# A change to a kernel

A Trainium2 kernel in Tile for eight cores. Each change is traced through the code before it is run; then its result is given, and at the end why.

## The inputs

From the reference program:

~~~python
D_MODEL = 1024
BATCH = 1
SEQ = 512
DEPTH = 1
CHUNK = 64
N_MIXERS = 2
N_GDN_LAYERS = (DEPTH + N_MIXERS - 1) // N_MIXERS
N_SB_LAYERS = DEPTH // N_MIXERS
GDN_HEAD_DIM = 128
GDN_QK_HEADS = D_MODEL // GDN_HEAD_DIM
GDN_V_HEADS = 2 * GDN_QK_HEADS
GDN_KEY_DIM = GDN_QK_HEADS * GDN_HEAD_DIM
GDN_VAL_DIM = GDN_V_HEADS * GDN_HEAD_DIM
GDN_CONV_DIM = 2 * GDN_KEY_DIM + GDN_VAL_DIM
GDN_IN_DIM = GDN_CONV_DIM + GDN_VAL_DIM + 2 * GDN_V_HEADS
CONV_WIDTH = 4
SB_HEAD_DIM = 64
SB_HEADS = D_MODEL // SB_HEAD_DIM
Q_BLOCK = 128
FFN_HIDDEN = -(-(8 * D_MODEL) // (3 * 256)) * 256
EPS = 1e-6
kernel_name = "hybrid_gdn_stickbreaking_trunk"
_drawn_inputs = setup_float32
def setup_float32(seed: int = 0) -> dict:
    key = jax.random.key(0)
    ks = jax.random.split(key, 20)
    nrm = jax.random.normal
    f32 = jnp.float32
    x = nrm(ks[0], (BATCH, SEQ, D_MODEL), f32)
    gdn_w_in = nrm(ks[1], (N_GDN_LAYERS, D_MODEL, GDN_IN_DIM), f32) * D_MODEL ** -0.5
    gdn_conv_w = nrm(ks[2], (N_GDN_LAYERS, GDN_CONV_DIM, CONV_WIDTH), f32) * CONV_WIDTH ** -0.5
    gdn_a_log = jnp.log(jax.random.uniform(ks[3], (N_GDN_LAYERS, GDN_V_HEADS), f32, 1.0, 16.0))
    dt = jnp.exp(jax.random.uniform(ks[4], (N_GDN_LAYERS, GDN_V_HEADS), f32,
                                    math.log(1e-3), math.log(1e-1)))
    gdn_dt_bias = dt + jnp.log(-jnp.expm1(-dt))
    gdn_norm_w = 1.0 + 0.02 * nrm(ks[5], (N_GDN_LAYERS, GDN_HEAD_DIM), f32)
    gdn_w_out = nrm(ks[6], (N_GDN_LAYERS, GDN_VAL_DIM, D_MODEL), f32) * GDN_VAL_DIM ** -0.5
    sb_w_qkv = nrm(ks[7], (N_SB_LAYERS, D_MODEL, 3 * D_MODEL), f32) * D_MODEL ** -0.5
    sb_w_o = nrm(ks[8], (N_SB_LAYERS, D_MODEL, D_MODEL), f32) * D_MODEL ** -0.5
    mix_norm_w = 1.0 + 0.02 * nrm(ks[9], (DEPTH, D_MODEL), f32)
    ffn_norm_w = 1.0 + 0.02 * nrm(ks[10], (DEPTH, D_MODEL), f32)
    ffn_w_gate = nrm(ks[11], (DEPTH, D_MODEL, FFN_HIDDEN), f32) * D_MODEL ** -0.5
    ffn_w_up = nrm(ks[12], (DEPTH, D_MODEL, FFN_HIDDEN), f32) * D_MODEL ** -0.5
    ffn_w_down = nrm(ks[13], (DEPTH, FFN_HIDDEN, D_MODEL), f32) * FFN_HIDDEN ** -0.5
    final_norm_w = 1.0 + 0.02 * nrm(ks[14], (D_MODEL,), f32)
    return {"x": x, "gdn_w_in": gdn_w_in, "gdn_conv_w": gdn_conv_w, "gdn_a_log": gdn_a_log,
            "gdn_dt_bias": gdn_dt_bias, "gdn_norm_w": gdn_norm_w, "gdn_w_out": gdn_w_out,
            "sb_w_qkv": sb_w_qkv, "sb_w_o": sb_w_o, "mix_norm_w": mix_norm_w,
            "ffn_norm_w": ffn_norm_w, "ffn_w_gate": ffn_w_gate, "ffn_w_up": ffn_w_up,
            "ffn_w_down": ffn_w_down, "final_norm_w": final_norm_w}
def setup_float32(seed=0):
    import zlib
    import numpy as np
    out = dict(_drawn_inputs(seed))
    spreads = {}
    factors = {'gdn_norm_w': 4.45, 'mix_norm_w': 2.993, 'ffn_norm_w': 4.415, 'final_norm_w': 2.871}
    for name, (base, spread) in spreads.items():
        noise = np.random.default_rng([zlib.crc32(name.encode()), seed]).standard_normal(out[name].shape)
        drawn = base * np.exp(spread * noise) if base else spread * noise
        out[name] = __import__('jax').numpy.asarray(drawn.astype(out[name].dtype))
    for name, factor in factors.items():
        out[name] = (out[name] * factor).astype(out[name].dtype)
    return out
def setup_inputs():
    return {k: jnp.asarray(v).astype(jnp.bfloat16) for k, v in setup_float32(0).items()}
~~~

## The kernel

This version passes the check below. Parts that the changes do not touch are left out, as marked.

~~~python
from concourse import mybir, masks
import concourse.bass as bass
from concourse.kernels.custom_comms import mesh
AF = mybir.ActivationFunctionType
ALU = mybir.AluOpType
BF = mybir.dt.bfloat16
F32 = mybir.dt.float32
G8 = [list(range(8))]
EPS = 1e-6
ALL = ("core_a", "core_b", "hbm")
def input_shard_spec():
    return {
        "ffn_w_gate": (None, None, ALL),
        "ffn_w_up": (None, None, ALL),
        "ffn_w_down": (None, ALL, None),
    }
def bc(ap, axis, n):
    a = ap.unsqueeze(axis)
    shp = list(a.shape)
    shp[axis] = n
    return a.broadcast_to(shp)
def kernel(tc, ins, outs):
    nc = tc.nc
    V, S, P, T = nc.vector, nc.scalar, nc.gpsimd, nc.tensor
    x = ins["x"][0]
    w_in = ins["gdn_w_in"][0].rearrange("(k p) n -> p k n", p=128)
    with tc.sbuf_pool(name="sb", bufs=1) as sb, tc.psum_pool(name="ps", bufs=8) as pp:
        def tl(shape, dt, name, tag=None):
            if tag:
                return sb.tile(shape, dt, name=name, tag=tag)
            return sb.tile(shape, dt, name=name)
        def bank(name, dt=F32, shape=None, tag="t"):
            return pp.tile(shape or [128, 512], dt, name=name, tag=tag, bufs={"t": 4, "f": 3, "s": 1}[tag])
        xt = [tl([128, 1024], BF, f"xt{n}", f"xt{n}") for n in range(4)]
        nrm = tl([17, 128], BF, "nrm")
        mxn = tl([8, 128], BF, "mxn")
        nc.sync.dma_start(xt[0][:], x[0:128, :])
        nc.sync.dma_start(mxn[:], ins["mix_norm_w"][0].rearrange("(k p) -> k p", p=128))
        for n in range(1, 4):
            nc.scalar.dma_start(xt[n][:], x[n * 128 : (n + 1) * 128, :])
        pid = nc.sync.partition_id()
        wk = tl([128, 8, 128], BF, "wk", "wk")
        wq = tl([128, 8, 128], BF, "wq", "wq")
        wv = tl([128, 8, 256], BF, "wv", "wv")
        wz = tl([128, 8, 256], BF, "wz", "wz")
        wba = tl([128, 8, 4], BF, "wba")
        cw = tl([128, 4, 4], BF, "cw")
        dt_b = tl([128, 2], BF, "dt_b")
        al_b = tl([128, 2], BF, "al_b")
        cv = ins["gdn_conv_w"][0]
        nc.sync.dma_start(wk[:], w_in[:, :, bass.ds(pid * 128 + 1024, 128)])
        nc.sync.dma_start(cw[:, 1, :], cv[bass.ds(pid * 128 + 1024, 128), :])
        nc.sync.dma_start(wba[:, :, 0:2], w_in[:, :, bass.ds(pid * 2 + 6144, 2)])
        nc.sync.dma_start(wba[:, :, 2:4], w_in[:, :, bass.ds(pid * 2 + 6160, 2)])
        nc.sync.dma_start(dt_b[:], ins["gdn_dt_bias"][0:1, bass.ds(pid * 2, 2)].partition_broadcast(128))
        nc.sync.dma_start(al_b[:], ins["gdn_a_log"][0:1, bass.ds(pid * 2, 2)].partition_broadcast(128))
        nc.sync.dma_start(wq[:], w_in[:, :, bass.ds(pid * 128, 128)])
        nc.sync.dma_start(cw[:, 0, :], cv[bass.ds(pid * 128, 128), :])
        nc.sync.dma_start(wv[:], w_in[:, :, bass.ds(pid * 256 + 2048, 256)])
        nc.sync.dma_start(cw[:, 2:4, :], cv[bass.ds(pid * 256 + 2048, 256), :].rearrange("(v p) j -> p v j", p=128))
        nc.sync.dma_start(wz[:], w_in[:, :, bass.ds(pid * 256 + 4096, 256)])
        nc.sync.dma_start(nrm[0:8, :], ins["ffn_norm_w"][0].rearrange("(k p) -> k p", p=128))
        nc.sync.dma_start(nrm[8:16, :], ins["final_norm_w"].rearrange("(k p) -> k p", p=128))
        nc.sync.dma_start(nrm[16:17, :], ins["gdn_norm_w"][0:1, :])
        xo = tl([64, 1024], BF, "xo")
        nc.sync.dma_start(xo[:], x[bass.ds(pid * 64, 64), :])
        wo = tl([128, 16, 1024], BF, "wo")
        for i in range(4):
# ... lines 69 to 72 left out
        nc.sync.dma_start(wg[:], ins["ffn_w_gate"][0].rearrange("(k p) n -> p k n", p=128))
        nc.sync.dma_start(wu[:], ins["ffn_w_up"][0].rearrange("(k p) n -> p k n", p=128))
        nc.sync.dma_start(wd[:, 0:2, :], ins["ffn_w_down"][0, 0:256, :].rearrange("(k p) n -> p k n", p=128))
        nc.sync.dma_start(wd[0:96, 2, :], ins["ffn_w_down"][0, 256:352, :])
        HS = [slice(0, 64), slice(64, 128)]
        E = mybir.EngineType
        v42 = lambda t: t.rearrange("p (n h) -> p n h", h=2)
        idb = tl([128, 128], BF, "idb")
        id32 = tl([128, 128], F32, "id32")
        mhalf = tl([128, 8], F32, "mhalf")
        U32 = tl([128, 128], F32, "U32")
        Ub = tl([128, 128], BF, "Ub")
        BD32 = tl([128, 128], F32, "BD32")
        Lb = tl([128, 128], BF, "Lb")
        half32 = tl([128, 2, 128], F32, "half32")
        mi = tl([128, 64], BF, "mi")
        ms = tl([128, 64], BF, "ms")
        U64 = tl([128, 64], BF, "U64")
        L64 = tl([128, 64], BF, "L64")
        ones = tl([128, 128], BF, "ones")
        warm = tl([128, 512], BF, "warm")
        nw = tl([128, 28], F32, "nw")
        hT = tl([128, 8, 512], BF, "hT", "big0")
        ssx = tl([128, 4], F32, "ssx")
        rx = tl([128, 4], F32, "rx")
        dg = tl([128, 4, 4, 128], BF, "dg")
        pj = tl([128, 4, 515], BF, "pj")
        rb = tl([128, 512], F32, "rb")
        psm = bank("psm", tag="s")
        pba = psm[:, 0:16].rearrange("p (n c) -> p n c", c=4)
        pst = psm[:, 32:64]
        def mkdg(eng, g):
            eng.tensor_tensor(dg[:, g], bc(idb[:], 1, 4), bc(cw[:, g, :], 2, 128), ALU.mult)
        def proj(gi, w, tag="f"):
            p = bank("pproj", tag=tag)
            for k in range(8):
                T.matmul(p[:], w[:, k, :], hT[:, k, :], start=(k == 0), stop=(k == 7))
            V.tensor_tensor(pj[:, gi, 3:515], p[:], rb[:], ALU.mult)
        def dummy(n):
            for _ in range(n):
                T.matmul(pwarm[:], warm[:, 0:128], warm[:], start=True, stop=True)
        b16 = tl([128, 128], BF, "b16")
        b32 = tl([128, 128], BF, "b32")
        def blockdiag(b, n):
            nb_ = 128 // n
            P.memset(b[:], 1.0)
            v = b[:].rearrange("p (a f) -> p a f", f=n)
            P.affine_select(out=v, in_=v, compare_op=ALU.is_ge, fill=0.0, base=0, pattern=[[-n, nb_], [0, n]], channel_multiplier=1)
            P.affine_select(out=v, in_=v, compare_op=ALU.is_ge, fill=0.0, base=n - 1, pattern=[[n, nb_], [0, n]], channel_multiplier=-1)
        with tc.manual_schedule(engines={E.PE, E.Activation, E.DVE, E.Pool}):
            S.preload_act_table_set("natural_log_exp_and_others")
            rxh = tl([128, 4], BF, "rxh")
            rxl = tl([128, 4], BF, "rxl")
            pwarm = bank("pwarm", tag="f")
            V.memset(warm[:], 0.0)
            V.memset(pj[:, :, 0:3], 0.0)
            masks.make_identity(nc, idb[:])
            P.memset(mhalf[:], -0.5)
            masks.make_identity(nc, id32[:])
            P.memset(U32[:], 1.0)
            P.affine_select(out=U32[:], in_=U32[:], compare_op=ALU.is_ge, fill=0.0, base=0, pattern=[[1, 128]], channel_multiplier=-1)
            P.memset(U32[0:64, 64:128], 0.0)
            P.tensor_copy(Ub[:], U32[:])
            P.memset(BD32[:], 0.0)
            P.memset(BD32[0:64, 0:64], 1.0)
            P.memset(BD32[64:128, 64:128], 1.0)
            P.memset(ones[:], 1.0)
            dummy(5)
            pnw = bank("pnw", BF, [128, 28], "f")
            T.transpose(pnw[:, 20:28], mxn[:], idb[0:8, 0:8])
            V.tensor_copy(nw[:, 20:28], pnw[:, 20:28])
            pt = {}
            for hf in range(2):
                for kk in range(2):
                    pt[hf, kk] = bank(f"pt{hf}{kk}", BF, [128, 4, 256])
            def xtr(n):
                for k in range(8):
                    T.transpose(pt[n // 2, k // 4][:, k % 4, (n % 2) * 128 : (n % 2) * 128 + 128], xt[n][:, k * 128 : (k + 1) * 128], idb[:])
            def xsq(n):
                junk = sb.tile([128, 1024], BF, name="junk", bufs=1)
                S.activation(junk[:], xt[n][:], AF.Square, scale=1.0 / 32, accum_out=ssx[:, n : n + 1])
            def xr(n):
                P.tensor_scalar(ssx[:, n : n + 1], ssx[:, n : n + 1], EPS, None, ALU.add)
                P.tensor_tensor(rx[:, n : n + 1], ssx[:, n : n + 1], mhalf[:, 0:1], ALU.pow)
            def xev(eng, hf, k):
                cs = slice(hf * 256, hf * 256 + 256)
                src = pt[hf, k // 4][:, k % 4, :]
                if eng is S:
                    S.activation(hT[:, k, cs], src, AF.Copy, scale=nw[:, 20 + k : 21 + k])
                else:
                    V.tensor_scalar(hT[:, k, cs], src, nw[:, 20 + k : 21 + k], None, ALU.mult)
            xtr(0)
            xtr(1)
            xsq(0)
            xr(0)
            P.tensor_tensor(Lb[:], BD32[:], U32[:], ALU.subtract)
            P.memset(mi[:], 0.0)
            P.memset(ms[:], 0.0)
            P.memset(half32[:], 0.0)
            P.memset(half32[0:64, 0, :], 1.0)
            P.memset(half32[64:128, 1, :], 1.0)
            for k in range(8):
                xev(V, 0, k)
            xsq(1)
            xr(1)
            for hs in HS:
                P.affine_select(out=mi[hs], in_=mi[hs], compare_op=ALU.is_ge, fill=-30000.0, base=0, pattern=[[1, 64]], channel_multiplier=-1)
            xtr(2)
            xtr(3)
            xsq(2)
            xr(2)
            dummy(2)
            for k in range(4):
                xev(V, 1, k)
            V.tensor_copy(rxh[:, 0:3], rx[:, 0:3])
            V.tensor_tensor(rxl[:, 0:3], rx[:, 0:3], rxh[:, 0:3], ALU.subtract)
            xsq(3)
            xr(3)
            for hs in HS:
                P.affine_select(out=ms[hs], in_=ms[hs], compare_op=ALU.is_gt, fill=-30000.0, base=0, pattern=[[-1, 64]], channel_multiplier=1)
            for hs in HS:
                P.tensor_copy(L64[hs], Lb[hs, hs])
                P.tensor_copy(U64[hs], Ub[hs, hs])
            for k in range(4, 8):
                xev(S, 1, k)
            V.tensor_copy(rxh[:, 3:4], rx[:, 3:4])
            V.tensor_tensor(rxl[:, 3:4], rx[:, 3:4], rxh[:, 3:4], ALU.subtract)
            mkdg(V, 1)
            pk_ = bank("pprojk", tag="f")
            prb = bank("prb", tag="f")
            def kproj(hf):
                cs = slice(hf * 256, hf * 256 + 256)
                for k in range(8):
                    T.matmul(pk_[:, cs], wk[:, k, :], hT[:, k, cs], start=(k == 0), stop=(k == 7))
            def baproj(hf):
                for n in (2 * hf, 2 * hf + 1):
                    for k in range(8):
                        T.matmul(pba[:, n, :], hT[:, k, n * 128 : (n + 1) * 128], wba[:, k, :], start=(k == 0), stop=(k == 7))
            def rbmm(ns):
                for n in ns:
                    T.matmul(prb[:, n * 128 : (n + 1) * 128], rxh[:, n : n + 1].broadcast_to([128, 128]), idb[:], start=True, stop=False)
                    T.matmul(prb[:, n * 128 : (n + 1) * 128], rxl[:, n : n + 1].broadcast_to([128, 128]), idb[:], start=False, stop=True)
            kproj(0)
            rbmm((0, 1, 2))
            baproj(0)
            kproj(1)
            baproj(1)
            rbmm((3,))
            u = tl([128, 2, 4, 2], F32, "u")
            V.tensor_tensor(u[:, 0], pba[:, :, 2:4], bc(rx[:], 2, 2), ALU.mult)
            V.scalar_tensor_tensor(u[:, 1], pba[:, :, 0:2], -1.0, bc(rx[:], 2, 2), ALU.mult, ALU.mult)
            V.tensor_tensor(u[:, 0], u[:, 0], bc(dt_b[:], 1, 4), ALU.add)
            uf = u[:].rearrange("p a n h -> p (a n h)")
            ua = tl([128, 16], F32, "ua")
# ... lines 227 to 234 left out
            S.activation(ua[:], ua[:], AF.Ln, bias=1.0)
            S.preload_act_table_set("exp_and_others")
            sp = tl([128, 16], F32, "sp")
            V.scalar_tensor_tensor(sp[:], uf, 0.0, ua[:], ALU.max, ALU.add)
            g = tl([128, 8], F32, "g")
            gb = tl([128, 8], BF, "gb")
            V.scalar_tensor_tensor(v42(gb[:]), v42(sp[:, 0:8]), -1.0, bc(eA[:], 1, 4), ALU.mult, ALU.mult)
            V.scalar_tensor_tensor(v42(g[:]), v42(sp[:, 0:8]), -1.0, bc(eA[:], 1, 4), ALU.mult, ALU.mult)
            gL = tl([128, 8, 64], BF, "gL")
            gU = tl([128, 8, 64], BF, "gU")
            st = tl([128, 7, 8], F32, "st")
            V.tensor_scalar(st[:, 5], sp[:, 8:16], -1.0, None, ALU.mult)
            V.tensor_tensor(gL[:], bc(L64[:], 1, 8), bc(gb[:], 2, 64), ALU.mult)
            blockdiag(b16, 16)
            blockdiag(b32, 32)
            P.tensor_tensor(gU[:], bc(U64[:], 1, 8), bc(gb[:], 2, 64), ALU.mult)
            pck = bank("pck")
            kth = tl([128, 512], F32, "kth")
            kT = tl([128, 512], BF, "kT")
            sqk = tl([128, 512], BF, "sqk")
            c0, c1 = slice(0, 256), slice(256, 512)
            bq = bank("pq")
            for k in range(4):
                T.matmul(bq[:], wq[:, k, :], hT[:, k, :], start=(k == 0), stop=False)
            for hf in range(2):
                cs = slice(hf * 256, hf * 256 + 256)
                for j in range(4):
                    T.matmul(pck[:, cs], dg[:, 1, j, :], pj[:, 1, hf * 256 + j : hf * 256 + j + 256], start=(j == 0), stop=(j == 3))
            pEs = bank("pEs", F32, [128, 8, 64])
            T.matmul(pEs[:], idb[:], bc(ms[:], 1, 8), start=True, stop=False)
            pEi = bank("pEi", F32, [128, 8, 64])
            T.matmul(pEi[:], idb[:], bc(mi[:], 1, 8), start=True, stop=False)
            for k in range(4, 6):
                T.matmul(bq[:], wq[:, k, :], hT[:, k, :], start=False, stop=False)
            T.matmul(pEs[:], Ub[:], gL[:], start=False, stop=True)
            for k in range(6, 8):
                T.matmul(bq[:], wq[:, k, :], hT[:, k, :], start=False, stop=(k == 7))
            ex = tl([128, 7, 8], F32, "ex")
            Es = tl([128, 8, 64], BF, "Es")
            Es2 = tl([128, 4, 2, 64], BF, "Es2")
            nb = tl([128, 8], F32, "nb")
            nbb = tl([128, 8], BF, "nbb")
            pKK = bank("pKK", F32, [128, 4, 64], "f")
            psk = psm[:, 96:100]
            rk2 = tl([128, 4], F32, "rk2")
            rk = tl([128, 4], F32, "rk")
            Ns = [tl([128, 4, 64], BF, f"N{i}") for i in range(2)]
            S.activation(nb[:], st[:, 5], AF.Exp)
            S.activation(kth[:, c0], pck[:, c0], AF.Tanh, scale=0.5)
            S.activation(kth[:, c1], pck[:, c1], AF.Tanh, scale=0.5)
            S.activation(Es[:], pEs[:], AF.Exp)
            V.tensor_scalar(nbb[:], nb[:], -1.0, None, ALU.mult)
            V.scalar_tensor_tensor(kT[:, c0], kth[:, c0], 1.0, pck[:, c0], ALU.add, ALU.mult)
            V.scalar_tensor_tensor(kT[:, c1], kth[:, c1], 1.0, pck[:, c1], ALU.add, ALU.mult)
            V.tensor_tensor(sqk[:, c0], kT[:, c0], kT[:, c0], ALU.mult)
            S.activation(sqk[:, c1], kT[:, c1], AF.Square)
            bv = [bank("pv0", tag="f"), None]
            def vproj(h, ks):
                for k in ks:
                    T.matmul(bv[h][:], wv[:, k, 128 * h : 128 * h + 128], hT[:, k, :], start=(k == 0), stop=(k == 7))
            for n in range(4):
                for c in range(2):
                    ks = kT[:, n * 128 + c * 64 : n * 128 + c * 64 + 64]
                    T.matmul(pKK[HS[c], n, :], ks, ks, start=True, stop=True)
            for n in range(4):
                T.matmul(psk[:, n : n + 1], sqk[:, n * 128 : (n + 1) * 128], ones[:, 0:1], start=True, stop=True)
            pkr = bank("pkr", BF, [128, 4, 128])
            for n in range(4):
                T.transpose(pkr[:, n, :], kT[:, n * 128 : (n + 1) * 128], idb[:])
            T.matmul(pst[:, 0:8], U32[:], g[:], start=True, stop=True)
            T.matmul(pst[:, 8:16], BD32[:], g[:], start=True, stop=True)
            T.matmul(pst[:, 16:24], half32[:, 0, :], g[:], start=True, stop=True)
            T.matmul(pst[:, 24:32], half32[:, 1, :], g[:], start=True, stop=True)
            T.matmul(pEi[:], Lb[:], gU[:], start=False, stop=True)
            vproj(0, range(0, 4))
            V.tensor_tensor(Es2[:, 0:2].rearrange("p n h j -> p (n h) j"), Es[:, 0:4], bc(nbb[:, 0:4], 2, 64), ALU.mult)
            V.tensor_scalar(rk2[:], psk[:], 4 * EPS, None, ALU.add)
            V.reciprocal(rk2[:], rk2[:])
            def mkN(i):
                for n in (2 * i, 2 * i + 1):
                    V.scalar_tensor_tensor(Ns[i][:, 2 * (n % 2) : 2 * (n % 2) + 2, :], bc(pKK[:, n, :], 1, 2), rk2[:, n : n + 1], Es2[:, n], ALU.mult, ALU.mult)
            mkN(0)
            V.tensor_tensor(Es2[:, 2:4].rearrange("p n h j -> p (n h) j"), Es[:, 4:8], bc(nbb[:, 4:8], 2, 64), ALU.mult)
            mkN(1)
            Ei = tl([128, 4, 2, 64], BF, "Ei")
            kr = tl([128, 4, 128], BF, "kr")
# ... lines 321 to 323 left out
            m64 = tl([128, 64], BF, "m64")
            exb = tl([128, 7, 8], BF, "exb")
            nbg = tl([128, 8], BF, "nbg")
            qraw = tl([128, 512], F32, "qraw")
            S.activation(qraw[:], bq[:], AF.Copy)
            S.activation(Ei[:].rearrange("p n h j -> p (n h) j"), pEi[:], AF.Exp)
            mplus = tl([128, 4], F32, "mplus")
            P.memset(mplus[:], 0.5)
            for hs in HS:
                P.tensor_copy(m16[hs], b16[hs, hs])
                P.tensor_copy(id64[hs], idb[hs, hs])
                P.tensor_tensor(m32[hs], b32[hs, hs], b16[hs, hs], ALU.subtract)
                P.tensor_tensor(m64[hs], ones[hs, hs], b32[hs, hs], ALU.subtract)
            mkdg(P, 0)
            def e_small():
                V.tensor_copy(st[:, 0:4, :].rearrange("p a b -> p (a b)"), pst[:, 0:32])
                V.tensor_tensor(st[:, 6], st[:, 0], st[:, 5], ALU.add)
                V.tensor_tensor(st[:, 4], st[:, 1], st[:, 0], ALU.subtract)
                S.activation(ex[:].rearrange("p a b -> p (a b)"), st[:].rearrange("p a b -> p (a b)"), AF.Exp)
                S.preload_act_table_set("silu_and_others")
                V.tensor_copy(exb[:].rearrange("p a b -> p (a b)"), ex[:].rearrange("p a b -> p (a b)"))
                V.scalar_tensor_tensor(v42(nbg[:]), v42(ex[:, 6]), -1.0, bc(rk2[:], 2, 2), ALU.mult, ALU.mult)
            def mm(out, lhsT, rhs, start=True, stop=True):
                for m in range(4):
                    for c in range(2):
                        T.matmul(out[HS[c], m, :], lhsT[HS[c], m, :], rhs[HS[c], m, :], start=start, stop=(start or m == 3))
            def pb(name, dt=F32):
                return bank(name, dt, [128, 4, 64])
            D = [dict(N=Ns[i]) for i in range(2)]
            kd = tl([128, 8, 128], BF, "kd")
            kbn = tl([128, 8, 128], BF, "kbn")
            def tstep(name, f, eng, add=None):
                def run():
                    ps_ = []
# ... lines 358 to 373 left out
            def first():
                ps_ = []
                for i in range(2):
# ... lines 377 to 384 left out
                    V.tensor_tensor(d["N16"][:], Ns[i][:], bc(m16[:], 1, 4), ALU.mult)
                    V.tensor_tensor(d["N16T"][:], pNT[:], bc(m16[:], 1, 4), ALU.mult)
                for i in range(2):
                    S.activation(D[i]["NT"][:], ps_[i][:], AF.Copy)
                for i in range(2):
                    d = D[i]
                    V.tensor_tensor(d["T1"][:], d["N16"][:], bc(id64[:], 1, 4), ALU.add)
                P.tensor_tensor(pj[:, 0, 3:515], qraw[:], rb[:], ALU.mult)
                for i in range(2):
                    P.tensor_tensor(D[i]["B32T"][:], D[i]["NT"][:], bc(m32[:], 1, 4), ALU.mult)
            def pool2():
                mkdg(P, 2)
                P.tensor_tensor(pj[:, 2, 3:515], vraw[0][:], rb[:], ALU.mult)
                mkdg(P, 3)
            def pool3():
                for i in range(2):
                    P.tensor_tensor(D[i]["B64T"][:], D[i]["NT"][:], bc(m64[:], 1, 4), ALU.mult)
                P.tensor_tensor(rk[:], rk2[:], mplus[:], ALU.pow)
                P.tensor_tensor(pj[:, 3, 3:515], vraw[1][:], rb[:], ALU.mult)
            def e_kd(m):
                S.activation(kd[:, m, :], kr[:, m // 2, :], AF.Copy, scale=ex[:, 4, m : m + 1])
            W1 = tl([128, 8, 128], BF, "W1")
            W2 = tl([128, 8, 64], BF, "W2")
            GT = tl([128, 8, 128], BF, "GT")
            BT = tl([128, 8, 64], BF, "BT")
            def mmw(p, lhsT, rhs, i, start=True):
                for m in range(4):
                    for c in range(2):
                        T.matmul(p[HS[c], m, :], lhsT[HS[c], m, :], rhs[HS[c], 4 * i + m, :], start=start, stop=(start or m == 3))
            def w1(i):
                p = bank("pW1", F32, [128, 4, 128])
                mmw(p, D[i]["T5"], kd, i)
                S.activation(W1[:, 4 * i : 4 * i + 2, :], p[:, 0:2], AF.Copy)
                V.tensor_copy(W1[:, 4 * i + 2 : 4 * i + 4, :], p[:, 2:4])
            def w2(i):
                p = pb("pW2")
                mmw(p, D[i]["T5"], ATf, i)
                S.activation(W2[:, 4 * i : 4 * i + 4, :], p[:], AF.Copy)
            def gt(i):
                p = bank("pGT", F32, [128, 4, 128])
                T.matmul(p[:], idb[:], W1[:, 4 * i : 4 * i + 4, :], start=True, stop=False)
                mmw(p, D[i]["X2"], W1, i, start=False)
                S.activation(GT[:, 4 * i : 4 * i + 2, :], p[:, 0:2], AF.Copy)
                V.tensor_copy(GT[:, 4 * i + 2 : 4 * i + 4, :], p[:, 2:4])
            def bt(i):
                p = pb("pBT")
                mmw(p, D[i]["X2"], W2, i)
                V.tensor_tensor(BT[:, 4 * i : 4 * i + 4, :], p[:], W2[:, 4 * i : 4 * i + 4, :], ALU.add)
# ... lines 433 to 450 left out
            AT = tl([128, 4, 2, 64], BF, "AT")
# ... lines 452 to 459 left out
            B = {}
            def u_qconv():
                B["pcq"] = p = bank("pcq", tag="f")
                for j in range(4):
                    T.matmul(p[:], dg[:, 0, j, :], pj[:, 0, j : j + 512], start=(j == 0), stop=(j == 3))
            def e_qconv():
                S.activation(qT[:], B["pcq"][:], AF.Silu)
# ... lines 467 to 476 left out
            def e_qk():
                S.activation(qk_s[:], B["pQK"][:], AF.Copy)
                S.activation(qr[:], B["pqr"][:], AF.Copy)
                P.tensor_tensor(sqq[:], qT[:], qT[:], ALU.mult)
                P.tensor_tensor(AT[:], bc(qk_s[:], 2, 2), Ei[:], ALU.mult)
            def u_psq():
                for n in range(4):
                    T.matmul(psm[:, 128 + n : 129 + n], sqq[:, n * 128 : (n + 1) * 128], ones[:, 0:1], start=True, stop=True)
# ... lines 485 to 489 left out
            vraw = [tl([128, 512], F32, f"vraw{h}") for h in range(2)]
            def e_v(h):
                S.activation(vraw[h][:], bv[h][:], AF.Copy)
            def u_v1(ks):
                def f():
                    if bv[1] is None:
                        bv[1] = bank("pv1", tag="f")
                    vproj(1, ks)
                return f
            def u_vconv(half):
                def f():
                    B["pvc", half] = p = bank("pvc", F32, [128, 2, 2, 128], "f")
                    for h in range(2):
                        for n2 in range(2):
                            n = half * 2 + n2
                            for j in range(4):
                                T.matmul(p[:, n2, h, :], pj[:, 2 + h, n * 128 + j : n * 128 + j + 128], dg[:, 2 + h, j, :], start=(j == 0), stop=(j == 3))
                return f
            def e_vconv(half):
                if half == 0:
                    V.tensor_tensor(v42(vsc[:]), v42(ex[:, 5]), bc(rk[:], 2, 2), ALU.mult)
                S.activation(vh[:, half * 2 : half * 2 + 2], B["pvc", half][:], AF.Silu)
                ms_ = slice(4 * half, 4 * half + 4)
                P.tensor_tensor(vb[:, ms_], vh[:, half * 2 : half * 2 + 2].rearrange("p n h d -> p (n h) d"), bc(vsc[:, ms_], 2, 128), ALU.mult)
            def u_z(n, part):
                def f():
                    if part == 0:
                        B["pz", n] = bank("pz", F32, [128, 256], "f")
                    for k in range(4 * part, 4 * part + 4):
                        T.matmul(B["pz", n][:], hT[:, k, n * 128 : (n + 1) * 128], wz[:, k, :], start=(k == 0), stop=(k == 7))
                return f
            def e_z(n):
                S.activation(sz[:, n, :], B["pz", n][:], AF.Silu, scale=rx[:, n : n + 1])
                P.tensor_tensor(sz[:, n, :], sz[:, n, :], sq[:, n : n + 1].broadcast_to([128, 256]), ALU.mult)
            nop = lambda: None
            def e0():
                S.activation(kr[:], pkr[:], AF.Copy)
                pool2()
            def u_nw():
                T.transpose(pnw[:, 0:17], nrm[:], idb[0:17, 0:17])
            def seq(*fs):
                def f():
                    for g_ in fs:
                        g_()
                return f
            kds = lambda *ms_: (lambda: [e_kd(m) for m in ms_])
            fill = [
                (lambda: vproj(0, range(4, 8)), e_small),
                (nop, seq(lambda: e_v(0), e0)),
                (u_v1(range(0, 4)), nop),
                (nop, kds(0, 1)),
                (u_qconv, e_qconv),
                (nop, kds(2, 3)),
                (u_v1(range(4, 8)), seq(lambda: e_v(1), pool3)),
                (u_qk, e_qk),
                (nop, kds(4, 5)),
                (u_vconv(0), nop),
                (nop, kds(6, 7)),
                (nop, nop),
                (u_vconv(1), nop),
            ]
            pend = nop
            for c_, (uu, ee) in zip(crit, fill):
                c_()
                pend()
# ... lines 555 to 557 left out
            QT = tl([128, 2, 8, 64], BF, "QT")
            MT = tl([128, 2, 8, 128], BF, "MT")
            def op_M(i, c, eng):
                p = bank("pMT", F32, [128, 4, 128])
                for m in range(4):
                    T.matmul(p[:, m, :], kbn[HS[c], 4 * i + m, :], GT[HS[c], 4 * i + m, :], start=True, stop=True)
                o_ = MT[:, c, 4 * i : 4 * i + 4, :]
                if eng is V:
                    V.tensor_copy(o_, p[:])
                else:
                    S.activation(o_, p[:], AF.Copy)
# ... lines 569 to 581 left out
            GV = {}
            def op_GV(ch):
                if ch > 6:
                    return
                n, c = ch // 2, ch % 2
                GV[ch] = p = bank("pGV", F32, [128, 2, 128])
                for h in range(2):
                    T.matmul(p[:, h, :], GT[HS[c], 2 * n + h, :], vb[HS[c], 2 * n + h, :], start=(h == 0), stop=(ch == 0 and h == 1))
            def chain(ch):
                n, c = ch // 2, ch % 2
                hist.append(list(Ss))
                if ch == 7:
                    return
                p = GV[ch]
                if ch > 0:
                    for h in range(2):
                        T.matmul(p[:, h, :], MT[:, c, 2 * n + h, :], Ss[h][:], start=False, stop=(h == 1))
                for h in range(2):
                    m = 2 * n + h
                    Sn = sb.tile([128, 128], BF, name=f"S{h}_{ch}")
                    if ch > 0:
                        V.scalar_tensor_tensor(Sn[:], Ss[h][:], ex[:, 2 + c, m : m + 1], p[:, h, :], ALU.mult, ALU.add)
                    else:
                        V.tensor_copy(Sn[:], p[:, h, :])
                    Ss[h] = Sn
                if ch >= 1:
                    op_GV(ch + 2)
# ... lines 609 to 618 left out
            def outa(n):
                po = B["po", n]
                for h in range(2):
                    m = 2 * n + h
                    jk = sb.tile([128, 128], BF, name="jk", bufs=2)
# ... lines 624 to 638 left out
            def dummy2(n):
                p = bank("pwarm2", tag="f")
                for _ in range(n):
                    T.matmul(p[:], warm[:, 0:128], warm[:], start=True, stop=True)
            P.tensor_tensor(kbn[:].rearrange("p (n h) d -> p n h d", h=2), bc(kr[:], 2, 2), bc(v42(nbg[:]), 3, 128), ALU.mult)
            P.tensor_tensor(dE[:], bc(id64[:], 1, 8), bc(exb[:, 0], 2, 64), ALU.mult)
            w1(0)
            e_vconv(0)
            w1(1)
            u_psq()
            gt(0)
            w2(0)
            z(0, 0)
            e_vconv(1)
            op_GV(0)
            op_GV(1)
            op_M(0, 1, V)
            op_M(0, 0, S)
            e_psq()
            z(0, 1)
            gt(1)
            u_nw()
            V.tensor_copy(nw[:, 0:17], pnw[:, 0:17])
            chain(0)
            op_GV(2)
            bt(0)
# ... lines 665 to 726 left out
            def normmm(j):
                for c in (2 * j, 2 * j + 1):
                    T.matmul(pn[:], ones[:], sqx[:, c, :], start=(c == 0), stop=(c == 7))
# ... lines 730 to 759 left out
        with tc.manual_schedule(engines={E.PE, E.Activation, E.DVE}):
            grp = []
            for i in range(3):
                for w in (wg, wu):
                    grp.append((i, w, bank("pgu", tag="t" if i < 2 else "f")))
            def gmm(i, w, p, ks):
                n = 128 if i < 2 else 96
                for k in ks:
                    T.matmul(p[0:n, :].rearrange("p (r t) -> p r t", t=64), w[:, k, i * 128 : i * 128 + n], h2A[k // 2][:, :, k % 2, :], start=(k == 0), stop=(k == 7))
# ... lines 769 to 772 left out
            def gate(i):
                n = 128 if i < 2 else 96
                gmm(*grp[2 * i], range(2, 8))
                tg = sb.tile([128, 512], F32, name="tg", bufs=1)
                sg_[i] = sb.tile([128, 512], BF, name="sg", bufs=1)
                sr_[i] = sb.tile([128, 512], BF, name="sr", bufs=2)
# ... lines 779 to 781 left out
            def up(i):
                n = 128 if i < 2 else 96
                gmm(*grp[2 * i + 1], range(2, 8))
                V.tensor_tensor(act[0:n, i, :], grp[2 * i + 1][2][0:n, :], sr_[i][0:n, :], ALU.mult)
# ... lines 786 to 860 left out
~~~

## The check

Each version is built for the chip and then run in the instruction-level simulator with its race detector on. The run must end, and the outputs must be finite and agree with the reference within bounds. A version can fail by a data race, a semaphore race, a deadlock, NaN or inf, wrong values, a read of memory that it has not written, or a refusal by the build. The simulator fills memory that was never written with NaN and refuses most reads of bytes that still belong to an earlier tile. Tile gives a tile its slot at its first write; tiles of one tag take their slots in the order in which the code first writes them, while other ready work may be reordered; a deadlock over slots is found when the kernel is built.

## Change 1, to the kernel above

~~~diff
--- before.py
+++ after.py
@@ -34,10 +34,9 @@
         xt = [tl([128, 1024], BF, f"xt{n}", f"xt{n}") for n in range(4)]
         nrm = tl([17, 128], BF, "nrm")
         mxn = tl([8, 128], BF, "mxn")
-        nc.sync.dma_start(xt[0][:], x[0:128, :])
-        nc.sync.dma_start(mxn[:], ins["mix_norm_w"][0].rearrange("(k p) -> k p", p=128))
-        for n in range(1, 4):
-            nc.scalar.dma_start(xt[n][:], x[n * 128 : (n + 1) * 128, :])
+        for n in range(4):
+            nc.sync.dma_start(xt[n][:], x[n * 128 : (n + 1) * 128, :])
+        nc.scalar.dma_start(mxn[:], ins["mix_norm_w"][0].rearrange("(k p) -> k p", p=128))
         pid = nc.sync.partition_id()
         wk = tl([128, 8, 128], BF, "wk", "wk")
         wq = tl([128, 8, 128], BF, "wq", "wq")
@@ -54,10 +53,10 @@
         nc.sync.dma_start(wba[:, :, 2:4], w_in[:, :, bass.ds(pid * 2 + 6160, 2)])
         nc.sync.dma_start(dt_b[:], ins["gdn_dt_bias"][0:1, bass.ds(pid * 2, 2)].partition_broadcast(128))
         nc.sync.dma_start(al_b[:], ins["gdn_a_log"][0:1, bass.ds(pid * 2, 2)].partition_broadcast(128))
+        nc.sync.dma_start(wv[:], w_in[:, :, bass.ds(pid * 256 + 2048, 256)])
+        nc.sync.dma_start(cw[:, 2:4, :], cv[bass.ds(pid * 256 + 2048, 256), :].rearrange("(v p) j -> p v j", p=128))
         nc.sync.dma_start(wq[:], w_in[:, :, bass.ds(pid * 128, 128)])
         nc.sync.dma_start(cw[:, 0, :], cv[bass.ds(pid * 128, 128), :])
-        nc.sync.dma_start(wv[:], w_in[:, :, bass.ds(pid * 256 + 2048, 256)])
-        nc.sync.dma_start(cw[:, 2:4, :], cv[bass.ds(pid * 256 + 2048, 256), :].rearrange("(v p) j -> p v j", p=128))
         nc.sync.dma_start(wz[:], w_in[:, :, bass.ds(pid * 256 + 4096, 256)])
         nc.sync.dma_start(nrm[0:8, :], ins["ffn_norm_w"][0].rearrange("(k p) -> k p", p=128))
         nc.sync.dma_start(nrm[8:16, :], ins["final_norm_w"].rearrange("(k p) -> k p", p=128))
@@ -78,13 +77,11 @@
         E = mybir.EngineType
         v42 = lambda t: t.rearrange("p (n h) -> p n h", h=2)
         idb = tl([128, 128], BF, "idb")
-        id32 = tl([128, 128], F32, "id32")
         mhalf = tl([128, 8], F32, "mhalf")
-        U32 = tl([128, 128], F32, "U32")
         Ub = tl([128, 128], BF, "Ub")
-        BD32 = tl([128, 128], F32, "BD32")
+        BDb = tl([128, 128], BF, "BDb")
         Lb = tl([128, 128], BF, "Lb")
-        half32 = tl([128, 2, 128], F32, "half32")
+        halfb = tl([128, 2, 128], BF, "halfb")
         mi = tl([128, 64], BF, "mi")
         ms = tl([128, 64], BF, "ms")
         U64 = tl([128, 64], BF, "U64")
@@ -128,19 +125,15 @@
             V.memset(pj[:, :, 0:3], 0.0)
             masks.make_identity(nc, idb[:])
             P.memset(mhalf[:], -0.5)
-            masks.make_identity(nc, id32[:])
-            P.memset(U32[:], 1.0)
-            P.affine_select(out=U32[:], in_=U32[:], compare_op=ALU.is_ge, fill=0.0, base=0, pattern=[[1, 128]], channel_multiplier=-1)
-            P.memset(U32[0:64, 64:128], 0.0)
-            P.tensor_copy(Ub[:], U32[:])
-            P.memset(BD32[:], 0.0)
-            P.memset(BD32[0:64, 0:64], 1.0)
-            P.memset(BD32[64:128, 64:128], 1.0)
+            P.memset(Ub[:], 1.0)
+            P.affine_select(out=Ub[:], in_=Ub[:], compare_op=ALU.is_ge, fill=0.0, base=0, pattern=[[1, 128]], channel_multiplier=-1)
+            P.memset(Ub[0:64, 64:128], 0.0)
+            P.memset(BDb[:], 0.0)
+            P.memset(BDb[0:64, 0:64], 1.0)
+            P.memset(BDb[64:128, 64:128], 1.0)
             P.memset(ones[:], 1.0)
             dummy(5)
             pnw = bank("pnw", BF, [128, 28], "f")
-            T.transpose(pnw[:, 20:28], mxn[:], idb[0:8, 0:8])
-            V.tensor_copy(nw[:, 20:28], pnw[:, 20:28])
             pt = {}
             for hf in range(2):
                 for kk in range(2):
@@ -162,30 +155,28 @@
                 else:
                     V.tensor_scalar(hT[:, k, cs], src, nw[:, 20 + k : 21 + k], None, ALU.mult)
             xtr(0)
+            T.transpose(pnw[:, 20:28], mxn[:], idb[0:8, 0:8])
+            V.tensor_copy(nw[:, 20:28], pnw[:, 20:28])
             xtr(1)
             xsq(0)
             xr(0)
-            P.tensor_tensor(Lb[:], BD32[:], U32[:], ALU.subtract)
+            P.tensor_tensor(Lb[:], BDb[:], Ub[:], ALU.subtract)
             P.memset(mi[:], 0.0)
             P.memset(ms[:], 0.0)
-            P.memset(half32[:], 0.0)
-            P.memset(half32[0:64, 0, :], 1.0)
-            P.memset(half32[64:128, 1, :], 1.0)
             for k in range(8):
                 xev(V, 0, k)
             xsq(1)
             xr(1)
-            for hs in HS:
-                P.affine_select(out=mi[hs], in_=mi[hs], compare_op=ALU.is_ge, fill=-30000.0, base=0, pattern=[[1, 64]], channel_multiplier=-1)
+            P.memset(halfb[:], 0.0)
+            P.memset(halfb[0:64, 0, :], 1.0)
+            P.memset(halfb[64:128, 1, :], 1.0)
             xtr(2)
             xtr(3)
             xsq(2)
             xr(2)
             dummy(2)
-            for k in range(4):
+            for k in range(5):
                 xev(V, 1, k)
-            V.tensor_copy(rxh[:, 0:3], rx[:, 0:3])
-            V.tensor_tensor(rxl[:, 0:3], rx[:, 0:3], rxh[:, 0:3], ALU.subtract)
             xsq(3)
             xr(3)
             for hs in HS:
@@ -193,10 +184,12 @@
             for hs in HS:
                 P.tensor_copy(L64[hs], Lb[hs, hs])
                 P.tensor_copy(U64[hs], Ub[hs, hs])
-            for k in range(4, 8):
+            for hs in HS:
+                P.affine_select(out=mi[hs], in_=mi[hs], compare_op=ALU.is_ge, fill=-30000.0, base=0, pattern=[[1, 64]], channel_multiplier=-1)
+            for k in range(5, 8):
                 xev(S, 1, k)
-            V.tensor_copy(rxh[:, 3:4], rx[:, 3:4])
-            V.tensor_tensor(rxl[:, 3:4], rx[:, 3:4], rxh[:, 3:4], ALU.subtract)
+            V.tensor_copy(rxh[:], rx[:])
+            V.tensor_tensor(rxl[:], rx[:], rxh[:], ALU.subtract)
             mkdg(V, 1)
             pk_ = bank("pprojk", tag="f")
             prb = bank("prb", tag="f")
@@ -213,11 +206,10 @@
                     T.matmul(prb[:, n * 128 : (n + 1) * 128], rxh[:, n : n + 1].broadcast_to([128, 128]), idb[:], start=True, stop=False)
                     T.matmul(prb[:, n * 128 : (n + 1) * 128], rxl[:, n : n + 1].broadcast_to([128, 128]), idb[:], start=False, stop=True)
             kproj(0)
-            rbmm((0, 1, 2))
             baproj(0)
             kproj(1)
+            rbmm((0, 1, 2, 3))
             baproj(1)
-            rbmm((3,))
             u = tl([128, 2, 4, 2], F32, "u")
             V.tensor_tensor(u[:, 0], pba[:, :, 2:4], bc(rx[:], 2, 2), ALU.mult)
             V.scalar_tensor_tensor(u[:, 1], pba[:, :, 0:2], -1.0, bc(rx[:], 2, 2), ALU.mult, ALU.mult)
@@ -238,6 +230,8 @@
             V.scalar_tensor_tensor(sp[:], uf, 0.0, ua[:], ALU.max, ALU.add)
             g = tl([128, 8], F32, "g")
             gb = tl([128, 8], BF, "gb")
+            gl = tl([128, 8], BF, "gl")
+            lb = tl([128, 2, 8], BF, "lb")
             V.scalar_tensor_tensor(v42(gb[:]), v42(sp[:, 0:8]), -1.0, bc(eA[:], 1, 4), ALU.mult, ALU.mult)
             V.scalar_tensor_tensor(v42(g[:]), v42(sp[:, 0:8]), -1.0, bc(eA[:], 1, 4), ALU.mult, ALU.mult)
             gL = tl([128, 8, 64], BF, "gL")
@@ -245,6 +239,9 @@
             st = tl([128, 7, 8], F32, "st")
             V.tensor_scalar(st[:, 5], sp[:, 8:16], -1.0, None, ALU.mult)
             V.tensor_tensor(gL[:], bc(L64[:], 1, 8), bc(gb[:], 2, 64), ALU.mult)
+            V.tensor_tensor(gl[:], g[:], gb[:], ALU.subtract)
+            V.tensor_copy(lb[:, 0], st[:, 5])
+            V.tensor_tensor(lb[:, 1], st[:, 5], lb[:, 0], ALU.subtract)
             blockdiag(b16, 16)
             blockdiag(b32, 32)
             P.tensor_tensor(gU[:], bc(U64[:], 1, 8), bc(gb[:], 2, 64), ALU.mult)
@@ -253,9 +250,11 @@
             kT = tl([128, 512], BF, "kT")
             sqk = tl([128, 512], BF, "sqk")
             c0, c1 = slice(0, 256), slice(256, 512)
-            bq = bank("pq")
-            for k in range(4):
-                T.matmul(bq[:], wq[:, k, :], hT[:, k, :], start=(k == 0), stop=False)
+            bv = [bank("pv0"), None]
+            def vproj(h, ks):
+                for k in ks:
+                    T.matmul(bv[h][:], wv[:, k, 128 * h : 128 * h + 128], hT[:, k, :], start=(k == 0), stop=(k == 7))
+            vproj(0, range(0, 4))
             for hf in range(2):
                 cs = slice(hf * 256, hf * 256 + 256)
                 for j in range(4):
@@ -264,34 +263,32 @@
             T.matmul(pEs[:], idb[:], bc(ms[:], 1, 8), start=True, stop=False)
             pEi = bank("pEi", F32, [128, 8, 64])
             T.matmul(pEi[:], idb[:], bc(mi[:], 1, 8), start=True, stop=False)
-            for k in range(4, 6):
-                T.matmul(bq[:], wq[:, k, :], hT[:, k, :], start=False, stop=False)
+            vproj(0, range(4, 6))
+            for i in range(2):
+                T.matmul(pEs[:], idb[:], bc(lb[:, i], 2, 64), start=False, stop=False)
             T.matmul(pEs[:], Ub[:], gL[:], start=False, stop=True)
-            for k in range(6, 8):
-                T.matmul(bq[:], wq[:, k, :], hT[:, k, :], start=False, stop=(k == 7))
+            for i, lh in enumerate((Ub[:], BDb[:], halfb[:, 0, :], halfb[:, 1, :])):
+                T.matmul(pst[:, 8 * i : 8 * i + 8], lh, gb[:], start=True, stop=False)
+                T.matmul(pst[:, 8 * i : 8 * i + 8], lh, gl[:], start=False, stop=True)
+            T.matmul(pEi[:], Lb[:], gU[:], start=False, stop=True)
+            vproj(0, range(6, 8))
             ex = tl([128, 7, 8], F32, "ex")
             Es = tl([128, 8, 64], BF, "Es")
-            Es2 = tl([128, 4, 2, 64], BF, "Es2")
-            nb = tl([128, 8], F32, "nb")
-            nbb = tl([128, 8], BF, "nbb")
             pKK = bank("pKK", F32, [128, 4, 64], "f")
             psk = psm[:, 96:100]
             rk2 = tl([128, 4], F32, "rk2")
             rk = tl([128, 4], F32, "rk")
             Ns = [tl([128, 4, 64], BF, f"N{i}") for i in range(2)]
-            S.activation(nb[:], st[:, 5], AF.Exp)
             S.activation(kth[:, c0], pck[:, c0], AF.Tanh, scale=0.5)
             S.activation(kth[:, c1], pck[:, c1], AF.Tanh, scale=0.5)
             S.activation(Es[:], pEs[:], AF.Exp)
-            V.tensor_scalar(nbb[:], nb[:], -1.0, None, ALU.mult)
+            V.tensor_copy(st[:, 0:4, :].rearrange("p a b -> p (a b)"), pst[:, 0:32])
+            V.tensor_tensor(st[:, 6], st[:, 0], st[:, 5], ALU.add)
+            V.tensor_tensor(st[:, 4], st[:, 1], st[:, 0], ALU.subtract)
             V.scalar_tensor_tensor(kT[:, c0], kth[:, c0], 1.0, pck[:, c0], ALU.add, ALU.mult)
             V.scalar_tensor_tensor(kT[:, c1], kth[:, c1], 1.0, pck[:, c1], ALU.add, ALU.mult)
             V.tensor_tensor(sqk[:, c0], kT[:, c0], kT[:, c0], ALU.mult)
             S.activation(sqk[:, c1], kT[:, c1], AF.Square)
-            bv = [bank("pv0", tag="f"), None]
-            def vproj(h, ks):
-                for k in ks:
-                    T.matmul(bv[h][:], wv[:, k, 128 * h : 128 * h + 128], hT[:, k, :], start=(k == 0), stop=(k == 7))
             for n in range(4):
                 for c in range(2):
                     ks = kT[:, n * 128 + c * 64 : n * 128 + c * 64 + 64]
@@ -301,20 +298,13 @@
             pkr = bank("pkr", BF, [128, 4, 128])
             for n in range(4):
                 T.transpose(pkr[:, n, :], kT[:, n * 128 : (n + 1) * 128], idb[:])
-            T.matmul(pst[:, 0:8], U32[:], g[:], start=True, stop=True)
-            T.matmul(pst[:, 8:16], BD32[:], g[:], start=True, stop=True)
-            T.matmul(pst[:, 16:24], half32[:, 0, :], g[:], start=True, stop=True)
-            T.matmul(pst[:, 24:32], half32[:, 1, :], g[:], start=True, stop=True)
-            T.matmul(pEi[:], Lb[:], gU[:], start=False, stop=True)
-            vproj(0, range(0, 4))
-            V.tensor_tensor(Es2[:, 0:2].rearrange("p n h j -> p (n h) j"), Es[:, 0:4], bc(nbb[:, 0:4], 2, 64), ALU.mult)
-            V.tensor_scalar(rk2[:], psk[:], 4 * EPS, None, ALU.add)
+            Esv = Es[:].rearrange("p (n h) j -> p n h j", h=2)
+            V.tensor_scalar(rk2[:], psk[:], -1.0, -4 * EPS, ALU.mult, ALU.add)
             V.reciprocal(rk2[:], rk2[:])
             def mkN(i):
                 for n in (2 * i, 2 * i + 1):
-                    V.scalar_tensor_tensor(Ns[i][:, 2 * (n % 2) : 2 * (n % 2) + 2, :], bc(pKK[:, n, :], 1, 2), rk2[:, n : n + 1], Es2[:, n], ALU.mult, ALU.mult)
+                    V.scalar_tensor_tensor(Ns[i][:, 2 * (n % 2) : 2 * (n % 2) + 2, :], bc(pKK[:, n, :], 1, 2), rk2[:, n : n + 1], Esv[:, n], ALU.mult, ALU.mult)
             mkN(0)
-            V.tensor_tensor(Es2[:, 2:4].rearrange("p n h j -> p (n h) j"), Es[:, 4:8], bc(nbb[:, 4:8], 2, 64), ALU.mult)
             mkN(1)
             Ei = tl([128, 4, 2, 64], BF, "Ei")
             kr = tl([128, 4, 128], BF, "kr")
@@ -325,8 +315,11 @@
             exb = tl([128, 7, 8], BF, "exb")
             nbg = tl([128, 8], BF, "nbg")
             qraw = tl([128, 512], F32, "qraw")
-            S.activation(qraw[:], bq[:], AF.Copy)
             S.activation(Ei[:].rearrange("p n h j -> p (n h) j"), pEi[:], AF.Exp)
+            S.activation(ex[:].rearrange("p a b -> p (a b)"), st[:].rearrange("p a b -> p (a b)"), AF.Exp)
+            S.preload_act_table_set("silu_and_others")
+            V.tensor_copy(exb[:].rearrange("p a b -> p (a b)"), ex[:].rearrange("p a b -> p (a b)"))
+            V.tensor_tensor(v42(nbg[:]), v42(ex[:, 6]), bc(rk2[:], 2, 2), ALU.mult)
             mplus = tl([128, 4], F32, "mplus")
             P.memset(mplus[:], 0.5)
             for hs in HS:
@@ -334,15 +327,8 @@
                 P.tensor_copy(id64[hs], idb[hs, hs])
                 P.tensor_tensor(m32[hs], b32[hs, hs], b16[hs, hs], ALU.subtract)
                 P.tensor_tensor(m64[hs], ones[hs, hs], b32[hs, hs], ALU.subtract)
-            mkdg(P, 0)
-            def e_small():
-                V.tensor_copy(st[:, 0:4, :].rearrange("p a b -> p (a b)"), pst[:, 0:32])
-                V.tensor_tensor(st[:, 6], st[:, 0], st[:, 5], ALU.add)
-                V.tensor_tensor(st[:, 4], st[:, 1], st[:, 0], ALU.subtract)
-                S.activation(ex[:].rearrange("p a b -> p (a b)"), st[:].rearrange("p a b -> p (a b)"), AF.Exp)
-                S.preload_act_table_set("silu_and_others")
-                V.tensor_copy(exb[:].rearrange("p a b -> p (a b)"), ex[:].rearrange("p a b -> p (a b)"))
-                V.scalar_tensor_tensor(v42(nbg[:]), v42(ex[:, 6]), -1.0, bc(rk2[:], 2, 2), ALU.mult, ALU.mult)
+            mkdg(P, 2)
+            mkdg(P, 3)
             def mm(out, lhsT, rhs, start=True, stop=True):
                 for m in range(4):
                     for c in range(2):
@@ -389,18 +375,27 @@
                 for i in range(2):
                     d = D[i]
                     V.tensor_tensor(d["T1"][:], d["N16"][:], bc(id64[:], 1, 4), ALU.add)
-                P.tensor_tensor(pj[:, 0, 3:515], qraw[:], rb[:], ALU.mult)
                 for i in range(2):
                     P.tensor_tensor(D[i]["B32T"][:], D[i]["NT"][:], bc(m32[:], 1, 4), ALU.mult)
-            def pool2():
-                mkdg(P, 2)
-                P.tensor_tensor(pj[:, 2, 3:515], vraw[0][:], rb[:], ALU.mult)
-                mkdg(P, 3)
+            def pool2(h):
+                P.tensor_tensor(pj[:, 2 + h, 3:515], vraw[h][:], rb[:], ALU.mult)
             def pool3():
                 for i in range(2):
                     P.tensor_tensor(D[i]["B64T"][:], D[i]["NT"][:], bc(m64[:], 1, 4), ALU.mult)
-                P.tensor_tensor(rk[:], rk2[:], mplus[:], ALU.pow)
-                P.tensor_tensor(pj[:, 3, 3:515], vraw[1][:], rb[:], ALU.mult)
+                P.tensor_scalar(rk[:], rk2[:], -1.0, None, ALU.mult)
+                P.tensor_tensor(rk[:], rk[:], mplus[:], ALU.pow)
+            def e_q():
+                S.activation(qraw[:], bq[0][:], AF.Copy)
+                mkdg(P, 0)
+                P.tensor_tensor(pj[:, 0, 3:515], qraw[:], rb[:], ALU.mult)
+            bq = []
+            def u_q(ks):
+                def f():
+                    if not bq:
+                        bq.append(bank("pq", tag="f"))
+                    for k in ks:
+                        T.matmul(bq[0][:], wq[:, k, :], hT[:, k, :], start=(k == 0), stop=(k == 7))
+                return f
             def e_kd(m):
                 S.activation(kd[:, m, :], kr[:, m // 2, :], AF.Copy, scale=ex[:, 4, m : m + 1])
             W1 = tl([128, 8, 128], BF, "W1")
@@ -524,7 +519,6 @@
             nop = lambda: None
             def e0():
                 S.activation(kr[:], pkr[:], AF.Copy)
-                pool2()
             def u_nw():
                 T.transpose(pnw[:, 0:17], nrm[:], idb[0:17, 0:17])
             def seq(*fs):
@@ -534,19 +528,19 @@
                 return f
             kds = lambda *ms_: (lambda: [e_kd(m) for m in ms_])
             fill = [
-                (lambda: vproj(0, range(4, 8)), e_small),
-                (nop, seq(lambda: e_v(0), e0)),
-                (u_v1(range(0, 4)), nop),
-                (nop, kds(0, 1)),
+                (u_v1(range(0, 3)), seq(lambda: e_v(0), lambda: pool2(0), e0)),
+                (u_v1(range(3, 6)), nop),
+                (u_v1(range(6, 8)), nop),
+                (nop, seq(lambda: e_v(1), lambda: pool2(1), pool3)),
+                (u_q(range(0, 3)), kds(0, 1)),
+                (u_vconv(0), nop),
+                (u_q(range(3, 8)), seq(e_q, kds(2, 3))),
+                (nop, kds(4, 5)),
+                (u_vconv(1), kds(6, 7)),
+                (nop, nop),
                 (u_qconv, e_qconv),
-                (nop, kds(2, 3)),
-                (u_v1(range(4, 8)), seq(lambda: e_v(1), pool3)),
+                (nop, nop),
                 (u_qk, e_qk),
-                (nop, kds(4, 5)),
-                (u_vconv(0), nop),
-                (nop, kds(6, 7)),
-                (nop, nop),
-                (u_vconv(1), nop),
             ]
             pend = nop
             for c_, (uu, ee) in zip(crit, fill):
~~~

### Trace

1. Hunks in order.
 - Loads: all `xt[n]` are now on the sync queue, `mxn` on the scalar queue; `wv` and `cw[:, 2:4]` go ahead of `wq` and `cw[:, 0]`.
 - Constants: `id32`, `U32`, `BD32`, `half32` are dropped; `BDb` and `halfb` are added in bf16; `Ub` is built directly.
 - Prologue: the `mxn` transpose into `pnw` moves after `xtr(0)`; the `mi` select moves later; `xev` splits 5/3 over V and S; `rxh`/`rxl` are done whole; `rbmm` is one call.
 - Decay: new `gl` and `lb`; `pv0` moves from tag "f" to tag "t" and takes the place of `pq`; `pEs` gets two `lb` matmuls; the `pst` matmuls become hi/lo pairs.
 - `nb`, `nbb`, `Es2` go; `rk2` becomes negative; `e_small` is inlined.
 - `pq` moves to tag "f" inside `u_q`; `pool2(h)`, `pool3`, `e_q` are regrouped.
 - `fill` is reordered: the v convolutions move to entries 5 and 8, `u_qconv` to entry 10, `u_qk` to entry 12.

2. Loads. Is any tile read before its new DMA? Tile tracks accesses, and every read (`xtr`, the `mxn` transpose, `proj`-style matmuls) follows its DMA in the code. Queue choice changes no data. Closed by the unchanged destination slices.

3. Constants. `Ub` gets `memset` 1.0, the select, then zero in `[0:64, 64:128]`: the same upper-triangular block matrix as `U32`. `BDb - Ub` gives `Lb`. All values are 0 or 1, exact in bf16. `halfb` is written after `xr(1)`, and its first reader is the `pst` loop much later. No printed line still names `U32`, `BD32`, `half32` or `id32`; the left-out lines are not visible on this.

4. Prologue. `nw[:, 20:28]` is written by V before `xev(V, 0, k)`, and PE issues the transpose before `xtr(1)`. `pt[0, *]` needs no `nw` to be filled. S reads `nw` in `xev(S, 1, k)` for k = 5, 6, 7, and V covers 0 to 4, so all eight columns of `hT` are written. `rxh[:]` reads `rx` after `xr(3)`. Closed.

5. Decay arithmetic. `pEs` now sums `ms`, the hi and lo parts of `st[:, 5]` and `Ub·gL`, so `Es` already carries the factor exp(st5) that `nb` supplied. The minus sign moves to `rk2 = 1/(-psk - 4*EPS)`. `nbg` drops its -1.0 in step. `rk` first negates `rk2`, so `pow` with 0.5 sees a positive base. Does anything get a NaN? `P.tensor_scalar(rk[:], rk2[:], -1.0, None, ALU.mult)` settles that.

6. `pst` in the `psm` bank. Each 8-column group is opened with `start=True` and closed by the next matmul. The Trainium skill's PSUM page says a first matmul clears the bits of the whole bank in its quadrants, which harms only groups that are still open. The pairs run back to back, `pba` finished earlier, and `psk` comes later. The `lb` operands are bf16 SBUF, legal as moving operands. V's copy of `pst[:, 0:32]` stands after all pairs. Nothing breaks.

7. Tag "t", four slots. First writes: `pv0`, `pck`, `pEs`, `pEi`, then `pkr`. `pkr` waits for a release; `pck` is freed by the two `kT` operations, which precede it and wait on nothing from `pkr`. `pEs` is freed by the Exp into `Es`, `pEi` by the Exp into `Ei`. `pv0` and `pkr` stay until the first pending `ee`, with two slots left for `first`. The bodies of `first` and `run` are partly left out, so their exact bank counts are not judged here.

8. Tag "f", three slots, up to the fill. First writes: `pwarm`, `pnw`, `pprojk`, `prb`, `pKK`. `pwarm` ends after its last dummy before `kproj`, as far as printed. When does `pnw` end? `u_nw` writes `pnw[:, 0:17]` and `V.tensor_copy(nw[:, 0:17], pnw[:, 0:17])` reads it, both after `gt(1)`, well past the fill loop. A tile is released only after all its accessors, so `pnw` holds one slot through the whole loop. Two slots rotate.

9. The fill loop. The printed head is `c_()` then `pend()`; the remaining lines are left out, but `pend = nop` shows each `ee` running one trip after its `uu`. By trip:
 - trip 0: `u_v1(range(0, 3))` first writes `pv1`. Slots: `pnw`, `pKK` (or already free), `pv1`. `pKK` is released by `mkN(1)`.
 - trip 2: `pv1` gets its k = 6 and 7.
 - trip 3's `ee` runs on trip 4: `e_v(1)` reads and frees `pv1`.
 - trip 4: `u_q(range(0, 3))` first writes `pq`. Slots: `pnw`, `pq`, one free.
 - trip 5: `u_vconv(0)` first writes `pvc` half 0. Slots: `pnw`, `pq`, `pvc0`. Full.
 - trip 6: `pq` is completed; trip 7 runs `e_q`, whose `S.activation(qraw[:], bq[0][:], AF.Copy)` frees `pq`.
 - trip 8: `u_vconv(1)` first writes `pvc` half 1. Slots: `pnw`, `pvc0`, `pvc1`. Full.
 - trip 10: `u_qconv` does `B["pcq"] = p = bank("pcq", tag="f")` and its matmuls. It needs a fourth slot.

10. Can a slot come free before trip 10's matmul? `pvc0` is read only by `e_vconv(0)` and `pvc1` only by `e_vconv(1)`. The new `fill` contains neither; its entries 5 and 8 pair `u_vconv` with `nop` and `kds(6, 7)`. Both are called in the unchanged text after the loop: `w1(0)`, `e_vconv(0)`, ..., `e_vconv(1)`. The third holder, `pnw`, is freed later still.

11. Could the scheduler move `e_vconv(0)` ahead? The block is `tc.manual_schedule(engines={E.PE, E.Activation, E.DVE, E.Pool})`, so the four engines keep code order. `e_vconv(0)` is `S.activation(vh..., AF.Silu)`. On ScalarE it follows `e_qconv`, `S.activation(qT[:], B["pcq"][:], AF.Silu)`, which waits for the `pcq` matmuls. Those wait for the slot that `e_vconv(0)` releases. The cycle is closed: `pcq` write → release of `pvc0` → `e_vconv(0)` on S → `e_qconv` on S → `pcq` write. The other two holders are no way out, since `e_vconv(1)` sits later on S and `u_nw` later on PE, behind the same `pcq` matmul.

12. The old order as a control on the count. There `u_qconv` stood at entry 4 and was drained on trip 5, while `u_vconv(0)` and `u_vconv(1)` stood at 9 and 12, the last entry. After them came `e_vconv(0)`, printed ahead of `z(0, 0)`, whose `pz` is also tag "f". Three slots therefore sufficed. The new order puts a first "f" write after both `pvc` halves and before either reader.

13. Remaining places. `vconv` inputs: `mkdg(P, 2)` and `mkdg(P, 3)` precede the loop, and `pool2(1)` runs on trip 4 before trip 5 reads `pj[:, 3]`. `e_q` fills `dg[:, 0]` and `pj[:, 0]` on trip 7, before trip 10. Both are sound. The `u_qk` body is partly left out and its banks are not guessed at.

14. Weighing. Arithmetic, operands and PSUM groups hold on the printed lines. The slot cycle on tag "f" at `pcq` holds on every schedule, since all participants are in engines with fixed order, and it would be met when the kernel is built. Forecast: a deadlock over PSUM slots.

Verdict before the run: it deadlocks (chance of passing: 4 in 100).

### Result

The version deadlocked.

~~~text
concourse.bass_interp.DeadlockException: Deadlock detected!
Tile pcq_845 (needed by I-846, InstMatmult from kernel.py::459) is waiting for a slot of tag 'f' of pool 'ps' (bufs=3); all of that tag's slots are held by pnw_196, pvc_687, pvc_782.
If the tiles on a line above must be live at the same time, raise bufs= for their tag or give some of them another tag.
Core 0, ins I-847, InstMatmult from kernel.py::459 deadlocked waiting for instruction I-846, InstMatmult from kernel.py::459 to start in instruction I-847
Core 0, ins I-848, InstMatmult from kernel.py::459 deadlocked waiting for instruction I-847, InstMatmult from kernel.py::459 to start in instruction I-848
Core 0, ins I-851, InstMatmult from kernel.py::335 deadlocked waiting for instruction I-849, InstMatmult from kernel.py::459 to start in instruction I-851
Core 0, ins I-852, InstMatmult from kernel.py::335 deadlocked waiting for instruction I-851, InstMatmult from kernel.py::335 to start in instruction I-852
Core 0, ins I-853, InstMatmult from kernel.py::335 deadlocked waiting for instruction I-852, InstMatmult from kernel.py::335 to start in instruction I-853
Core 0, ins I-854, InstMatmult from kernel.py::335 deadlocked waiting for instruction I-852, InstMatmult from kernels/tile_own_2
~~~

## Trying a fix

Steps 10 and 11 found this fault: `pcq_845` at I-846 is the tag 'f' tile that the three holders `pnw_196`, `pvc_687` and `pvc_782` block. Both `e_vconv` readers must be issued ahead of `u_qconv`; doing both also leaves two slots for whatever `u_qk` needs.

~~~diff
--- before.py
+++ after.py
@@ -534,8 +534,8 @@
                 (nop, seq(lambda: e_v(1), lambda: pool2(1), pool3)),
                 (u_q(range(0, 3)), kds(0, 1)),
-                (u_vconv(0), nop),
+                (u_vconv(0), lambda: e_vconv(0)),
                 (u_q(range(3, 8)), seq(e_q, kds(2, 3))),
                 (nop, kds(4, 5)),
-                (u_vconv(1), kds(6, 7)),
+                (u_vconv(1), seq(kds(6, 7), lambda: e_vconv(1))),
                 (nop, nop),
                 (u_qconv, e_qconv),
@@ -638,5 +638,4 @@
             P.tensor_tensor(dE[:], bc(id64[:], 1, 8), bc(exb[:, 0], 2, 64), ALU.mult)
             w1(0)
-            e_vconv(0)
             w1(1)
             u_psq()
@@ -644,5 +643,4 @@
             w2(0)
             z(0, 0)
-            e_vconv(1)
             op_GV(0)
             op_GV(1)
~~~

The first `pvc` is read on trip 6 and the second on trip 9, so only `pnw` remains when `pcq` is written on trip 10. `rk` is ready from trip 4 and `ex` before the loop. The risks rest on left-out lines: `vh`, `vb` and `vsc` must be defined before the loop, `u_qk` must need at most two 'f' slots, and the last pending `e_qk` must be run after the loop. All three are likely. Chance of passing: 85 in 100.

The patched version passed the check.

The run confirms the slots and the order, though not on a chip, and the patch cures the fault. The cause's "Both `e_vconv` readers must be issued ahead of `u_qconv`" overstates: `pcq` needs one. Moving both leaves two free slots for `u_qk`, but how many it takes rests on left-out lines, so whether one moved reader would do for the whole loop is not shown. `pnw` still keeps a slot and could be split.

## Why change 1 failed

The deciding rule is that a slot is held until its tile's last access; it comes from the code, whose tag "f" has three slots, and from the message. In the fixed order of the manual schedule, a reader that releases a slot cannot stand behind work that waits for that slot. The order before the change protected these lines: `u_qconv` preceded both `u_vconv` entries.

On a chip. The build stops while the instructions are being ordered, so no program exists and nothing reaches a chip.

The trace in hindsight. The forecast of a deadlock was right, by the right cause. Steps 8 to 11 decided it.

Step 9 says "`pnw`, `pq`, one free" at trip 4. This holds if, as is likely, the left-out call of `uu` follows `pend()`: `e_v(1)`, the `ee` of trip 3, then reads `pv1` for the last time before `pq` is first written.

Step 7's list of first writes leaves out the four `pt` tiles, which come first on tag "t". Their last readers, the `xev` calls, stand before `pv0` is written, so the conclusion is unchanged.

Steps 7 and 13 left the banks of `first`, `run` and `u_qk` open; the patched version, with those lines unchanged, shows that they fit there.

To carry over. When fill work in a fixed-order schedule is reordered, list the holders of each small tag at every first write, and check that enough holders have a last reader that waits, through its engine's order or its inputs, for nothing that needs the new tile.
